# Multi-block token mixer: pooling, gated recurrence, attention, convolution and feed-forward layers

A Trainium2 kernel in raw Bass, and a series of changes to it. Each change is traced through the code, then its result is given.

Weight slabs, numbered by `(pair, j)`, are loaded by SP into `raw[j]`; `split` makes a rounded part `w_hi[j]` on ACT and the remainder `w_lo[j]` on DVE, and PE multiplies both with split activations into the PSUM banks `acc`. The semaphores `raw_in`, `hi_done`, `lo_done`, `tile_done` and `acc_free` order this pipeline. `lo_done` starts at 2, so that `load(pair, j)` waits for `split(pair - 1, j)` and `slab_ready(pair, j)` waits for `split(pair, j)`. Other steps are counted per engine on `V`, `A`, `G` and `T`, and `loop` adds a per-pass offset to these counts. In `head`, two heads per pass, PE projects one slab and scores the previous head, ACT and DVE evacuate and decay the results, and the same buffer's next slab is split.

## The inputs

The reference program's inputs, by name, type and shape:

~~~text
x: float32 [1, 256, 1024]
norm_g: float32 [2, 1024]
pool_w_in: float32 [1, 1024, 4096]
pool_w_grp: float32 [1, 4, 512, 512]
pool_scale: float32 [1, 2048]
pool_w_out: float32 [1, 2048, 1024]
hgrn_w_in: float32 [1, 1024, 8192]
hgrn_lower_bounds: float32 [2, 2048]
hgrn_norm_g: float32 [1, 2048]
hgrn_w_out: float32 [1, 2048, 1024]
final_g: float32 [1024]
c_2: float32 [1, 1024]
ctx_2: float32 [1, 256, 1024]
c_ctx_2: float32 [1024]
ada_w_2: float32 [1, 1024, 6144]
ada_b_2: float32 [1, 6144]
norm1_g_2: float32 [1, 1024]
w_in_2: float32 [1, 1024, 2560]
na_rpb_2: float32 [1, 8, 15, 31]
sg_norm_g_2: float32 [1, 256]
sg_norm_b_2: float32 [1, 256]
sg_w_2: float32 [1, 4, 128, 128]
sg_b_2: float32 [1, 4, 128]
cv_w_2: float32 [1, 31, 256]
cv_b_2: float32 [1, 256]
cv_norm_g_2: float32 [1, 256]
cv_norm_b_2: float32 [1, 256]
w_out_2: float32 [1, 1024, 1024]
norm2_g_2: float32 [1, 1024]
ffn_w_up_2: float32 [1, 1024, 5632]
ffn_conv_w_2: float32 [1, 3, 2816]
ffn_conv_b_2: float32 [1, 2816]
ffn_w_down_2: float32 [1, 2816, 1024]
final_norm_g_2: float32 [1024]
~~~

## The kernel

This version passes the check below. Parts that the changes do not touch are left out, as marked.

~~~python
from contextlib import ExitStack, contextmanager
import concourse.bass as bass
from concourse import mybir
P = 128
TOK = 256
D = 1024
KD = D // P
INNER = 2048
KI = INNER // P
HEADS = KI
ATT = 512
NA_HEADS = 8
DFF = 2816
KF = DFF // P
GRID = 64
TAPS = 31
SLAB = 4096
EPS = 1e-6
LEVELS = 8
F32 = mybir.dt.float32
F32R = mybir.dt.float32r
U8 = mybir.dt.uint8
I32 = mybir.dt.int32
ALU = mybir.AluOpType
ACT = mybir.ActivationFunctionType
AX_X = mybir.AxisListType.X
PE_, ACT_, DVE_, POOL_, SP_ = "PE", "ACT", "DVE", "POOL", "SP"
class Signal:
    def __init__(self, nc, stack, name):
        self.sem = stack.enter_context(nc.semaphore(name))
        self.count = 0
        self.offset = 0
        self.all = None
    def on(self, instruction, k=1):
        instruction.then_inc(self.sem, k)
        self.count += k
        return (self.sem, self.offset + self.count)
def build(nc, h, out):
    stack = ExitStack()
    with stack:
        _build(nc, h, out, stack)
def _build(nc, h, out, stack):
    pe, act, dve, pool, sp = nc.tensor, nc.scalar, nc.vector, nc.gpsimd, nc.sync
    stack.enter_context(nc.allow_non_contiguous_dma(reason="short rows of parameters"))
    base = (nc.sbuf_base + 63) // 64 * 64
    top = [base]
    def at(offset, name, shape, dt=F32):
        return nc.alloc_sbuf_tensor_at(name, [P] + shape, dt, offset=offset)
    def size(shape, dt):
        n = 1
        for x in shape:
            n *= x
        return (n * (1 if dt == U8 else 4) + 31) // 32 * 32
    def fixed(name, shape, dt=F32):
        t = at(top[0], name, shape, dt)
        top[0] += size(shape, dt)
        return t
    class Region:
        def __init__(self, nbytes):
            self.start, self.end = top[0], top[0] + nbytes
            top[0] = self.end
            assert self.end <= nc.sbuf_usable_end, (self.end, nc.sbuf_usable_end)
            self.next = self.start
        def restart(self, skip=0):
            self.next = self.start + skip
        def new(self, name, shape, dt=F32):
            t = at(self.next, name, shape, dt)
            self.next += size(shape, dt)
            assert self.next <= self.end, (name, self.next - self.end)
            return t
    raw = [fixed(f"raw{j}", [SLAB]) for j in range(2)]
    w_hi = [fixed(f"w_hi{j}", [SLAB], F32R) for j in range(2)]
    w_lo = [fixed(f"w_lo{j}", [SLAB], F32R) for j in range(2)]
    XT = fixed("XT", [KD, TOK])
    XH = fixed("XH", [KD, TOK], F32R)
    XL = fixed("XL", [KD, TOK], F32R)
    ident = fixed("ident", [P])
    ones = fixed("ones", [P])
    block64 = fixed("block64", [P])
    sel8 = fixed("sel8", [15])
    table = [fixed(f"table{n}", [w]) for n, w in enumerate((128, 116, 88))]
    mod = fixed("mod", [48])
    mod_ctx = fixed("mod_ctx", [16])
    silu_c = fixed("silu_c", [16])
    lb = fixed("lb", [4, KI])
    gain = fixed("gain", [4, KD])
    mask_diag = fixed("mask_diag", [P], U8)
    mask_level = fixed("mask_level", [7, 64], U8)
    rstd = fixed("rstd", [2, TOK])
    stats = fixed("stats", [2, 8])
    soft = fixed("soft", [2, 4])
    rM = Region(2 * KF * TOK * 4)
    rR = Region(nc.sbuf_usable_end - top[0])
    acc = [stack.enter_context(nc.psum_tensor(f"acc{b}", [P, 512], F32)) for b in range(4)]
    misc = [stack.enter_context(nc.psum_tensor(f"misc{b}", [P, 512], F32)) for b in range(4)]
    def sig(name):
        return Signal(nc, stack, name)
    raw_in = [sig(f"raw_in{j}") for j in range(2)]
    hi_done = sig("hi_done")
    lo_done = sig("lo_done")
    tile_done = sig("tile_done")
    acc_free = [sig(f"acc_free{b}") for b in range(4)]
    V, A, G, T = (sig(n) for n in ("vector_step", "scalar_step", "pool_step", "tensor_step"))
    step_of = {V: dve, A: act, G: pool, T: pe}
    chains = (V, A, G, T)
    def wait(eng, *tokens):
        for t in tokens:
            if t is not None:
                eng.wait_ge(t[0], t[1])
    def v(f, *after, **k):
        wait(dve, *after)
        return V.on(f())
    def a(f, *after):
        wait(act, *after)
        return A.on(f())
    def g(f, *after):
        wait(pool, *after)
        return G.on(f())
    def latest(chain):
        return (chain.sem, chain.offset + chain.count)
    @contextmanager
    def loop(passes, **per):
        each = [per.get(n, 0) for n in "VAGT"]
        before = [c.count for c in chains]
        with nc.Fori(0, passes) as i:
            for c, n, k in zip(chains, each, before):
                c.offset, c.count = i * n + k, 0
            yield i
            got = [c.count for c in chains]
        for c, n, k in zip(chains, each, before):
            c.offset, c.count = 0, k + n * passes
        assert got == each, f"steps counted in a pass: {got}, stated: {each}"
    def earlier(token, steps):
        return (token[0], token[1] - steps)
    def view(t, offset, *dims):
        whole = t[:, :] if len(t.shape) == 2 else t[:, :, :]
        return bass.AP(whole.tensor, offset, [list(whole.ap[0])] + [list(d) for d in dims])
    def load(pair, j, src, first=False):
        if not first:
            sp.wait_ge(lo_done.sem, 2 * pair + j + 1)
        parts = src if isinstance(src, list) else [src]
        k, n = parts[0].shape[1:]
        dst = raw[j][:, 0:k * n * len(parts)].rearrange("p (k m n) -> p k m n", k=k, m=len(parts))
        for m, part in enumerate(parts):
            sp.dma_start(dst[:, :, m, :], part).then_inc(raw_in[j].sem, 64 // len(parts))
    def split(pair, j, tiles_before, width=SLAB):
        act.wait_ge(raw_in[j].sem, 64 * pair + 64)
        if tiles_before is not None:
            act.wait_ge(tile_done.sem, tiles_before)
        act.activation(w_hi[j][:, 0:width], raw[j][:, 0:width], ACT.Copy).then_inc(hi_done.sem, 1)
        dve.wait_ge(hi_done.sem, 2 * pair + j + 1)
        dve.tensor_tensor(w_lo[j][:, 0:width], raw[j][:, 0:width], w_hi[j][:, 0:width].bitcast(F32),
                          ALU.subtract).then_inc(lo_done.sem, 1)
    def weights(j, k, skip=0, n=None):
        n = SLAB // k if n is None else n
        return [w[j][:, 0:n * k].rearrange("p (k n) -> p k n", k=k) for w in (w_hi, w_lo)]
    def slab_ready(pair, j):
        pe.wait_ge(lo_done.sem, 2 * pair + j + 3)
    def project(q, b, w, cols, X, K):
        pe.wait_ge(acc_free[b].sem, q + 1)
        (wh, wl), (xh, xl) = w, X
        o = acc[b][:, 0:TOK]
        for k in range(K):
            pe.matmul(o, wh[:, k, cols:cols + P], xh[:, k, :], start=k == 0, stop=False)
            pe.matmul(o, wh[:, k, cols:cols + P], xl[:, k, :], start=False, stop=False)
            m = pe.matmul(o, wl[:, k, cols:cols + P], xh[:, k, :], start=False, stop=k == K - 1)
        m.then_inc(tile_done.sem, 1)
    def project_tokens(q, b, w, cols, width, X, K, half, at_col=0, first=True, last=True):
        if first:
            pe.wait_ge(acc_free[b].sem, q + 1)
        (wh, wl), (xh, xl) = w, X
        o = acc[b][:, at_col:at_col + width]
        ts = slice(half * P, half * P + P)
        for k in range(K):
            pe.matmul(o, xh[:, k, ts], wh[:, k, cols:cols + width], start=k == 0, stop=False)
            pe.matmul(o, xh[:, k, ts], wl[:, k, cols:cols + width], start=False, stop=False)
            m = pe.matmul(o, xl[:, k, ts], wh[:, k, cols:cols + width], start=False, stop=k == K - 1)
        if last:
            m.then_inc(tile_done.sem, 1)
    def complete(eng, q, b):
        eng.wait_ge(tile_done.sem, 4 * q + b + 1)
    def freed(q, b, instruction):
        instruction.then_inc(acc_free[b].sem, 1)
        return (acc_free[b].sem, q + 2)
    def rows(w, k):
        return w.rearrange("(k p) n -> p k n", k=k)
    w_pool_in = rows(h["pool_w_in"][0], KD)
    w_grp = h["pool_w_grp"][0]
    w_pool_out = rows(h["pool_w_out"][0], KI)
    w_hgrn_in = rows(h["hgrn_w_in"][0], KD)
    w_hgrn_out = rows(h["hgrn_w_out"][0], KI)
    w_in2 = rows(h["w_in_2"][0], KD)
    w_out2 = rows(h["w_out_2"][0], KD)
    w_up = rows(h["ffn_w_up_2"][0], KD)
    w_down = rows(h["ffn_w_down_2"][0], KF)
    w_ada = rows(h["ada_w_2"][0], KD)
    def pool_in(grp, gate):
        return w_pool_in[:, :, bass.ds(grp * 512 + gate * INNER, 512)]
    def pool_grp(grp):
        return w_grp[bass.ds(grp, 1)].rearrange("a (k p) n -> p (a k) n", k=4)
    def out_slab(w, n):
        return w[:, :, bass.ds(n * 256, 256)]
    def head_slab(n):
        return [w_hgrn_in[:, :, bass.ds(n * P + m * INNER, P)] for m in range(4)]
    def up_slab(n):
        return [w_up[:, :, bass.ds(n * 256 + m * DFF, 256)] for m in range(2)]
    def down_slab(n):
        return w_down[:, :, bass.ds(n * P, P)]
    s_x, s_par, s_ctx, s_row, s_pad, s_bias, s_scr = (sig(n) for n in (
        "x_in", "parameters_in", "context_in", "rows_in", "padded_in", "bias_in", "scratch_out"))
    s_ada = [sig(f"ada_in{n}") for n in range(2)]
    rM.restart()
    x_tok = rM.new("x_tok", [2, D])
    par = [rM.new(f"par{n}", [P]) for n in range(3)]
    rR.restart()
    band = rR.new("band", [4, 384])
    iota_i = rM.new("iota_i", [TOK], I32)
    iota_f = rM.new("iota_f", [TOK])
    inverse = rM.new("inverse", [TOK])
    mask_f = rM.new("mask_f", [7, 64])
    SQ = rM.new("SQ", [KD, TOK])
    XN = rM.new("XN", [KD, TOK])
    sp.dma_start(x_tok[:, :, :], h["x"][0].rearrange("(a p) n -> p a n", a=2)).then_inc(s_x.sem, 16)
    place = {}
    n_par = 0
    for n, names in enumerate((
            ("norm_g", "pool_scale", "hgrn_lower_bounds", "hgrn_norm_g", "final_g", "c_2", "c_ctx_2",
             "norm1_g_2", "norm2_g_2", "final_norm_g_2"),
            ("ada_b_2", "cv_w_2", "cv_b_2", "cv_norm_g_2", "cv_norm_b_2"),
            ("ffn_conv_w_2", "ffn_conv_b_2"))):
        r = 0
        for name in names:
            src = h[name]
            s = src.shape
            flat = {1: "(r c) -> r c", 2: "a (r c) -> (a r) c", 3: "a b (r c) -> (a b r) c"}[len(s)]
            src = src.rearrange(flat, c=P)
            k = src.shape[0]
            if n_par >= 0:
                sp.dma_start(par[n][r:r + k, :], src).then_inc(s_par.sem, 16)
            n_par += 1
            place[name] = (n, r, k)
            r += k
    def param(name, i=0, n=1):
        t, r, k = place[name]
        if isinstance(i, int):
            return table[t][:, r + i:r + i + n]
        return table[t][:, bass.ds(i + r, n)]
    one = g(lambda: pool.memset(ident[:, :], 0.0))
    ident_ok = g(lambda: pool.affine_select(out=ident[:, :], in_=ident[:, :], compare_op=ALU.not_equal, fill=1.0,
                                            base=0, pattern=[[-1, P]], channel_multiplier=1), one)
    ones_ok = v(lambda: dve.memset(ones[:, :], 1.0))
    v(lambda: dve.memset(block64[:, :], 0.0))
    z = v(lambda: dve.memset(sel8[:, :], 0.0))
    v(lambda: dve.memset(block64[0:64, 0:64], 1.0), z)
    v(lambda: dve.memset(block64[64:P, 64:P], 1.0))
    sel_ok = v(lambda: dve.memset(sel8[:, 7:8], 1.0))
    for b in range(4):
        dve.sem_inc(acc_free[b].sem, 1)
    dve.sem_inc(lo_done.sem, 2)
    m1 = g(lambda: pool.memset(mask_f[:, :, :], 1.0))
    for l in range(7):
        B = 1 << l
        mk = mask_f[:, l, :].rearrange("p (n b) -> p n b", b=B)
        t1 = g(lambda: pool.affine_select(out=mk, in_=mk, compare_op=ALU.is_ge, fill=0.0, base=0,
                                          pattern=[[-2 * B, 64 // B], [0, B]], channel_multiplier=1), m1)
        mask_ok = g(lambda: pool.affine_select(out=mk, in_=mk, compare_op=ALU.is_ge, fill=0.0, base=B - 1,
                                               pattern=[[2 * B, 64 // B], [0, B]], channel_multiplier=-1), t1)
    i1 = g(lambda: pool.iota(iota_i[:, :], pattern=[[1, TOK]], base=1, channel_multiplier=0))
    b1 = g(lambda: pool.memset(band[:, :, :], 1.0))
    for n in range(4):
        w = 2 << n
        for half, (c0, c1) in enumerate(((0, 256), (256, 384))):
            bb = band[:, n, c0:c1]
            b2 = g(lambda: pool.affine_select(out=bb, in_=bb, compare_op=ALU.is_ge, fill=0.0, base=0,
                                              pattern=[[1, c1 - c0]], channel_multiplier=-1), b1)
            b3 = g(lambda: pool.affine_select(out=bb, in_=bb, compare_op=ALU.is_ge, fill=0.0, base=w - 1,
                                              pattern=[[-1, c1 - c0]], channel_multiplier=1), b2)
    f1 = v(lambda: dve.tensor_copy(iota_f[:, :], iota_i[:, :]), i1, b3, mask_ok)
    v(lambda: dve.tensor_copy(mask_level[:, :, :], mask_f[:, :, :]))
    mask2_ok = v(lambda: dve.tensor_copy(mask_diag[:, :], ident[:, :]), ident_ok)
    for n in range(4):
        w = 2 << n
        f2 = v(lambda: dve.tensor_scalar(inverse[:, :], iota_f[:, :], float(w), None, ALU.min), f1)
        f3 = v(lambda: dve.reciprocal(inverse[:, :], inverse[:, :]), f2)
        v(lambda: dve.tensor_tensor(band[:, n, 0:256], band[:, n, 0:256], inverse[:, :], ALU.mult), f3)
        f1 = v(lambda: dve.tensor_tensor(band[:, n, 256:384], band[:, n, 256:384], inverse[:, P:TOK], ALU.mult))
        for c in (0, 256):
            f1 = v(lambda: dve.tensor_tensor(band[:, n, c:c + P], band[:, n, c:c + P], ident[:, :], ALU.subtract), f1)
    band_ok = f1
    pe.wait_ge(s_par.sem, 16 * n_par)
    wait(pe, ident_ok)
    for n, wdt in enumerate((128, 116, 88)):
        m = pe.transpose(misc[3][:, n * P:n * P + wdt], par[n][0:wdt, :], ident[0:wdt, 0:wdt])
    par_t = T.on(m)
    for n, wdt in enumerate((128, 116, 88)):
        par_ok = v(lambda: dve.tensor_copy(table[n][:, :], misc[3][:, n * P:n * P + wdt]), par_t)
    def turn_in(src, dst, arrived, frees):
        wait(pe, arrived, *frees)
        done = []
        for n, (half, kq) in enumerate(((0, 0), (0, 4), (1, 0), (1, 4))):
            for k in range(4):
                m = pe.transpose(misc[n][:, k * P:k * P + P],
                                 src[:, half, (kq + k) * P:(kq + k + 1) * P], ident[:, :])
            t = T.on(m)
            done.append(v(lambda: dve.tensor_copy(
                dst[:, kq:kq + 4, half * P:half * P + P],
                misc[n][:, :].rearrange("p (k t) -> p k t", k=4)), t))
        return done[-1]
    x_ok = turn_in(x_tok, XT, (s_x.sem, 16), (par_ok,))
    r0 = param("hgrn_lower_bounds", 0, KI)
# ... lines 311 to 323 left out
    def rms(X, sq, xn, ready, bank, free):
        t = a(lambda: act.activation(sq[:, :, :], X[:, :, :], ACT.Square, bias=0.0), ready)
        wait(pe, t, free, ones_ok)
        for k in range(KD):
            m = pe.matmul(misc[bank][:, 0:TOK], ones[:, :], sq[:, k, :], start=k == 0, stop=k == KD - 1)
        t = T.on(m)
        t = v(lambda: dve.tensor_scalar(rstd[:, 0, :], misc[bank][:, 0:TOK], 1.0 / D, EPS, ALU.mult, ALU.add), t)
        t = a(lambda: act.activation(rstd[:, 1, :], rstd[:, 0, :], ACT.Sqrt, bias=0.0), t)
        t = v(lambda: dve.reciprocal(rstd[:, 0, :], rstd[:, 1, :]), t)
        r = view(rstd, 0, (0, KD), (1, TOK))
        return v(lambda: dve.tensor_tensor(xn[:, :, :], X[:, :, :], r, ALU.mult), t)
    def halves(src, hi, lo, k, ready, scale=None, shift=None):
        if scale is not None:
            if shift is None:
                ready = v(lambda: dve.tensor_scalar(src[:, k, :], src[:, k, :], scale, None, ALU.mult), ready)
            else:
                ready = v(lambda: dve.tensor_scalar(src[:, k, :], src[:, k, :], scale, shift, ALU.mult, ALU.add), ready)
        t = a(lambda: act.activation(hi[:, k, :], src[:, k, :], ACT.Copy), ready)
        return v(lambda: dve.tensor_tensor(lo[:, k, :], src[:, k, :], hi[:, k, :].bitcast(F32), ALU.subtract), t)
# ... lines 343 to 353 left out
    MH = rM.new("MH", [KF, TOK], F32R)
    ML = rM.new("ML", [KF, TOK], F32R)
    def ada_load(chunk, n, turn, after):
        wait(pool, after)
        pool.dma_start(ada_raw[n % 2][:, :, :], w_ada[:, 2 * n:2 * n + 2, bass.ds(chunk * 512, 512)])\
            .then_inc(s_ada[n % 2].sem, 16)
    def ada(chunk, turn, context):
# ... lines 361 to 377 left out
        for who in range(1 + context):
            for n in range(4):
                m = pe.matmul(misc[1][:, 4 * who + n:4 * who + n + 1], ada_acc[:, who, n * P:n * P + P],
                              ones[:, 0:1], start=True, stop=True)
        t = T.on(m)
        tb, r, _ = place["ada_b_2"]
# ... lines 384 to 392 left out
    X = (XH, XL)
# ... lines 394 to 480 left out
    def late_ada(n):
        for k in range(2):
            ada_load(8 + n, k, 16 + 2 * n, latest(V))
        ada(8 + n, 16 + 2 * n, False)
    x_ok = out_projection(pair, q, w_pool_out, between=late_ada, V=18, T=2)
    for b in range(3):
        wait(act, (acc_free[b].sem, q + 3))
    pair, q = pair + 2, q + 2
    rM.restart()
    SQ2 = rM.new("SQ2", [KD, TOK])
    XN2 = rM.new("XN2", [KD, TOK])
    t = rms(XT, SQ2, XN2, x_ok, 0, latest(V))
    for k in range(KD):
        xn_ok = halves(XN2, XH, XL, k, t, param("norm_g", KD + k))
    wait(pe, xn_ok)
    rM.restart()
    KQ = rM.new("KQ", [LEVELS * 2, TOK])
    QK = [rM.new(f"QK{j}", [2, TOK]) for j in range(2)]
    DD = [rM.new(f"DD{j}", [2, TOK]) for j in range(2)]
    AT = [rM.new(f"AT{j}", [3, P]) for j in range(2)]
    VT = [rM.new(f"VT{j}", [2, P]) for j in range(2)]
    sigma = rM.new("sigma", [2, TOK])
    gsig = [rM.new(f"gsig{j}", [TOK]) for j in range(2)]
    rR.restart()
    O = rR.new("O", [HEADS + 2, TOK])
    SG = rR.new("SG", [HEADS, TOK])
    zs = xn_ok
    for t0 in (KQ, *QK, *AT, *VT):
        zs = g(lambda: pool.memset(t0[:, :, :], 0.0), zs)
    wait(pe, zs)
    wait(act, zs, x_ok)
    wait(dve, zs)
    def score_matmuls(j):
        kk, qq = QK[j][:, 0, :], QK[j][:, 1, :]
        for n in range(2):
            pe.matmul(misc[0][:, n * P:n * P + P], kk[:, n * P:n * P + P], qq[:, n * P:n * P + P],
                      start=True, stop=True)
        col = 2 * P
        for l in range(7):
            B = 1 << l
            for n in range(2):
                bank, c = divmod(col, 512)
                lhs = kk[:, n * P:n * P + P] if l == 0 else KQ[:, 2 * l, n * P:n * P + P]
                rhs = view(KQ, (2 * l + 1) * TOK + n * P + B, (2 * B, 64 // B), (1, B))
                o = misc[bank][:, c:c + 64].rearrange("p (n b) -> p n b", b=B)
                pe.matmul(o, lhs, rhs, start=True, stop=True)
                col += 64
        bank, c = divmod(col, 512)
        return T.on(pe.matmul(misc[bank][:, c:c + P], KQ[:, 14, 0:P], KQ[:, 15, P:TOK], start=True, stop=True))
    def score_copies(j):
        md = view(mask_diag, 0, (0, 2), (1, P))
        t = v(lambda: dve.copy_predicated(AT[j][:, 0:3:2, :], md, misc[0][:, 0:2 * P].rearrange("p (n t) -> p n t", n=2)))
        col = 2 * P
        for l in range(7):
            B = 1 << l
            bank, c = divmod(col, 512)
            dims = [(2 * B, 64 // B), (1, B)]
            o = view(AT[j], B, (2 * P, 2), *dims)
            m = view(mask_level, l * 64, (0, 2), (B, 64 // B), (1, B))
            d = misc[bank][:, c:c + P].rearrange("p (n m b) -> p n m b", n=2, b=B)
            dve.drain()
            t = v(lambda: dve.copy_predicated(o, m, d))
            col += P
        bank, c = divmod(col, 512)
        return v(lambda: dve.tensor_copy(AT[j][:, 1, :], misc[bank][:, c:c + P]), t)
    def value_matmuls(j):
        o = misc[3][:, 0:TOK]
        pe.matmul(o, VT[j][:, 0, :], AT[j][:, 0:2, :], start=True, stop=False)
        return T.on(pe.matmul(o[:, P:TOK], VT[j][:, 1, :], AT[j][:, 2, :], start=False, stop=True))
    def levels(j, ready):
        for l in range(LEVELS):
            B = 1 << l
            dims = [(2 * B, P // B), (TOK + B, 2), (1, B)]
            src, dec, o = view(QK[j], 0, *dims), view(DD[j], 0, *dims), view(KQ, l * 2 * TOK, *dims)
            made = v(lambda: dve.tensor_tensor(o, src, dec, ALU.mult), ready)
            if l < LEVELS - 1:
                other = view(DD[j], TOK + 2 * B - 1, (2 * B, P // B), (-B, 2), (0, B))
                ready = v(lambda: dve.tensor_tensor(dec, dec, other, ALU.mult))
        return made
    def head(i, j, q0, pair0):
        n, q, pair = 2 * i + j, q0 + 2 * i + j, pair0 + i
        load(pair, j, head_slab(n))
        before_v, before_a = latest(V), latest(A)
        o = view(ones, 0, (0, 2), (1, P))
        suffix = g(lambda: pool.tensor_tensor(DD[j][:, 0, :].rearrange("p (a t) -> p a t", a=2), o, o, ALU.mult),
                   before_v)
        slab_ready(pair, j)
        project(q, 0, W8[j], 0, X, KD)
        project(q, 1, W8[j], P, X, KD)
        wait(pe, (V.sem, before_v[1] - V_AFTER_COPY), before_a)
        o_done = value_matmuls(j)
        project(q, 2, W8[j], 3 * P, X, KD)
        for half in range(2):
            project_tokens(q, 3, W8[j], 2 * P, P, X, KD, half, at_col=half * P, first=half == 0,
                           last=half == 1)
        wait(pe, before_v)
        scored = score_matmuls(1 - j)
        complete(act, q, 0)
        freed(q, 0, act.activation(QK[j][:, 1, :], acc[0][:, 0:TOK], ACT.Copy))
        complete(act, q, 1)
        wait(act, before_a)
        act.activation(sigma[:, 0, :], acc[1][:, 0:TOK], ACT.Sigmoid, bias=0.0, scale=-1.0)
        sig_ok = freed(q, 1, act.activation(sigma[:, 1, :], acc[1][:, 0:TOK], ACT.Sigmoid, bias=0.0))
        l0, l1 = lb[:, 0, bass.ds(n, 1)], lb[:, 1, bass.ds(n, 1)]
        wait(act, sig_ok)
        a(lambda: act.activation(QK[j][:, 0, :], sigma[:, 0, :], ACT.Copy, scale=l1))
        factors = a(lambda: act.activation(DD[j][:, 1, :], sigma[:, 1, :], ACT.Identity, bias=l0, scale=l1))
        a(lambda: act.activation(O[:, bass.ds(n, 1), :], misc[3][:, 0:TOK], ACT.Copy), o_done)
        complete(act, q, 2)
        g_ok = a(lambda: act.activation(gsig[j][:, :], acc[2][:, 0:TOK], ACT.Sigmoid, bias=0.0))
        complete(act, q, 3)
        freed(q, 3, act.activation(VT[j][:, :, :], acc[3][:, 0:TOK].rearrange("p (a d) -> p a d", a=2), ACT.Copy))
        wait(dve, g_ok, scored)
        freed(q, 2, dve.scalar_tensor_tensor(out=SG[:, bass.ds(n, 1), :], in0=acc[2][:, 0:TOK],
                                             scalar=param("hgrn_norm_g", n, 1), in1=gsig[j][:, :],
                                             op0=ALU.mult, op1=ALU.mult))
        score_copies(1 - j)
        split(pair + 1, j, 4 * q + 4)
        wait(dve, factors, suffix)
        levels(j, None)
    V_AFTER_COPY = 2 * LEVELS - 1
    VH = V_AFTER_COPY + 9
    with loop(HEADS // 2, V=2 * VH, A=8, G=2, T=4) as i:
        head(i, 0, q, pair)
        head(i, 1, q, pair)
    pair, q = pair + HEADS // 2, q + HEADS
    wait(pe, latest(V), latest(A))
    t = value_matmuls(0)
    scored = score_matmuls(1)
    a(lambda: act.activation(O[:, HEADS, :], misc[3][:, 0:TOK], ACT.Copy), t)
    wait(dve, scored)
    t = score_copies(1)
    wait(pe, t, latest(A))
    t = value_matmuls(1)
    o_ok = a(lambda: act.activation(O[:, HEADS + 1, :], misc[3][:, 0:TOK], ACT.Copy), t)
    rM.restart()
    OSQ = rM.new("OSQ", [HEADS, TOK])
    L8 = at(rM.start + KI * TOK * 4, "L8", [8, P])
    R8 = at(rM.start + (KF + KI) * TOK * 4, "R8", [2, 512])
    t = g(lambda: pool.memset(L8[0:8, :, :], 0.0), o_ok)
    sel_rows = g(lambda: pool.affine_select(out=L8[0:8, :, :], in_=L8[0:8, :, :], compare_op=ALU.not_equal,
                                            fill=1.0, base=0, pattern=[[-1, 8], [0, P]], channel_multiplier=1), t)
    wait(act, o_ok)
    for c in range(2):
        t = a(lambda: act.activation(OSQ[:, 8 * c:8 * c + 8, :], O[:, 2 + 8 * c:10 + 8 * c, :], ACT.Square, bias=0.0))
        wait(pe, t, sel_ok)
        for n in range(8):
            m = pe.matmul(misc[0][0:8, c * TOK:c * TOK + TOK], sel8[:, 7 - n:15 - n], OSQ[:, 8 * c + n, :],
                          start=n == 0, stop=n == 7)
        t = T.on(m)
    t = v(lambda: dve.tensor_scalar(R8[0:8, 0, :], misc[0][0:8, :], 1.0 / P, EPS, ALU.mult, ALU.add), t)
    t = a(lambda: act.activation(R8[0:8, 1, :], R8[0:8, 0, :], ACT.Sqrt, bias=0.0), t)
    root = v(lambda: dve.reciprocal(R8[0:8, 0, :], R8[0:8, 1, :]), t)
    rM.restart()
    MH = rM.new("MH_b", [KF, TOK], F32R)
    ML = rM.new("ML_b", [KF, TOK], F32R)
    wait(pe, root, sel_rows)
    wait(act, root)
    read = {0: root, 1: root}
    for n in range(0, HEADS, 2):
        b = (n // 2) % 2
        bank = misc[1 + b]
        wait(pe, read[b])
        for k in range(2):
            m = pe.matmul(bank[:, k * TOK:k * TOK + TOK], L8[0:8, (n + k) % 8, :],
                          R8[0:8, 0, (n // 8) * TOK:(n // 8) * TOK + TOK], start=True, stop=True)
        t = T.on(m)
        both = slice(n + 2, n + 4)
        pv = bank[:, :].rearrange("p (k t) -> p k t", k=2)
        read[b] = t = v(lambda: dve.tensor_tensor(O[:, both, :], O[:, both, :], pv, ALU.mult), t)
        t = v(lambda: dve.tensor_tensor(O[:, both, :], O[:, both, :], SG[:, n:n + 2, :], ALU.mult), t)
        t = a(lambda: act.activation(MH[:, n:n + 2, :], O[:, both, :], ACT.Copy), t)
        m_ok = v(lambda: dve.tensor_tensor(ML[:, n:n + 2, :], O[:, both, :], MH[:, n:n + 2, :].bitcast(F32),
                                           ALU.subtract), t)
    wait(pe, m_ok)
# ... lines 656 to 658 left out
    MIXH = rM.new("MIXH", [8, TOK], F32R)
    MIXL = rM.new("MIXL", [8, TOK], F32R)
    HCH = rM.new("HCH", [KD, TOK], F32R)
    HCL = rM.new("HCL", [KD, TOK], F32R)
    QT = rM.new("QT", [4, TOK])
    CP = rM.new("CP", [2, TOK + TAPS - 1])
    CA = rM.new("CA", [2, TOK])
    U = rM.new("U", [2, TOK])
    rR.restart()
    BIAS = rR.new("BIAS", [2, NA_HEADS, TOK])
    KT = rR.new("KT", [4, 2 * TOK])
    VV = rR.new("VV", [4, ATT])
    VG = rR.new("VG", [2, TOK])
    SR = rR.new("SR", [2, TOK])
    BS = rM.new("BS", [2, P])
    WS = rstd[:, :, :].rearrange("p a (b q) -> p (a b) q", b=2)
    c_tok = at(rM.start, "c_tok", [2, D])
    XC = at(rM.start + 8192, "XC", [KD, TOK])
# ... lines 677 to 680 left out
    REL = 31
    rpb = at(rM.start + 36864 + 512, "rpb", [REL])
    scratch = nc.dram_tensor("rpb_padded", (NA_HEADS * 15, P), F32, kind="Internal").ap()
    def cols2(n, width=512):
        return w_in2[:, :, n:n + width]
    load(pair, 0, cols2(2048))
    load(pair, 1, cols2(1536))
    for b in range(4):
        for eng in (sp, pool, act, dve, pe):
            eng.wait_ge(acc_free[b].sem, q + 1)
    sp.dma_start(c_tok[:, :, :], h["ctx_2"][0].rearrange("(a p) n -> p a n", a=2)).then_inc(s_ctx.sem, 16)
    def whole(name):
        return h[name].ap if False else h[name]
    def spread(name, offset, n, parts):
        return bass.AP(h[name].tensor, offset, [[0, parts], [1, n]])
    n_rows = 0
    for k, name in enumerate(("sg_norm_g_2", "sg_norm_b_2")):
        sp.dma_start(SR[:, k, :], spread(name, 0, 256, P)).then_inc(s_row.sem, 16)
        n_rows += 16
    for n in range(4):
        sp.dma_start(BS[64 * (n % 2):64 * (n % 2) + 64, n // 2, :], spread("sg_b_2", n * P, P, 64))\
          .then_inc(s_row.sem, 16)
        n_rows += 16
    sp.dma_start(ws_in[:, :, :], h["sg_w_2"][0].rearrange("g p q -> p g q")).then_inc(s_row.sem, 16)
    n_rows += 16
    sp.dma_start(rpb[0:120, :], h["na_rpb_2"].rearrange("a h r c -> (a h r) c")).then_inc(s_pad.sem, 16)
    t = g(lambda: pool.memset(pad[:, :], 0.0))
    back = view(rpb, REL - 1, (-1, REL))
    t = g(lambda: pool.tensor_copy(pad[0:120, 48:48 + REL], bass.AP(back.tensor, REL - 1, [[back.ap[0][0], 120], [-1, REL]])),
          t, (s_pad.sem, 16))
    wait(sp, t)
    sp.dma_start(scratch, pad[0:120, :]).then_inc(s_scr.sem, 16)
    sp.wait_ge(s_scr.sem, 16)
    n_bias = 0
    for r in range(4):
        for r2 in range(4):
            dst = BIAS[64 * (r % 2):64 * (r % 2) + 64, r // 2, :, (3 - r2) * GRID:(4 - r2) * GRID]
            src = bass.AP(scratch.tensor, (r2 - r + 7) * P, [[1, 64], [15 * P, NA_HEADS], [1, GRID]])
            sp.dma_start(dst, src).then_inc(s_bias.sem, 16)
            n_bias += 16
    pool.wait_ge(s_bias.sem, n_bias)
    for a0 in range(2):
        for r in range(2):
            part = BIAS[64 * r:64 * r + 64, a0, :, :].rearrange("p h (r c) -> p (h r) c", c=GRID)
            left, right = part[:, :, 16:64], part[:, :, 0:48]
            t = g(lambda: pool.affine_select(out=left, in_=left, compare_op=ALU.is_ge, fill=-1e30, base=55,
                                             pattern=[[0, 32], [-1, 48]], channel_multiplier=-1))
            bias_ok = g(lambda: pool.affine_select(out=right, in_=right, compare_op=ALU.is_ge, fill=-1e30,
                                                   base=-56, pattern=[[0, 32], [1, 48]],
                                                   channel_multiplier=1), t)
# ... lines 731 to 743 left out
    HC = (HCH, HCL)
# ... lines 745 to 763 left out
    def conv(k0, k1):
        for k in range(k0, k1):
            for f in range(2):
                w, x = param("cv_w_2", 2 * k + f), CP[:, f, k:k + TOK]
                if k == 0:
                    chain[f] = v(lambda: dve.tensor_scalar(CA[:, f, :], x, w, param("cv_b_2", f), ALU.mult,
                                                           ALU.add), (acc_free[f].sem, q + 1), chain[f])
                else:
                    chain[f] = v(lambda: dve.scalar_tensor_tensor(out=CA[:, f, :], in0=x, scalar=w, in1=CA[:, f, :],
                                                                  op0=ALU.mult, op1=ALU.add), chain[f])
# ... lines 774 to 821 left out
    uv = U[:, :, :].rearrange("p f (a t) -> p f a t", a=2)
    bsv = view(BS, 0, (P, 2), (0, 2), (1, P))
    t = v(lambda: dve.tensor_tensor(mv, mv, bsv, ALU.add))
    t = v(lambda: dve.tensor_tensor(uv, uv, mv, ALU.mult), t)
# ... lines 826 to 862 left out
    SS = [at(rM.start + 16384 + 2048 * n, f"SS{n}", [512]) for n in range(2)]
    EE = [at(rM.start + 20480 + 2048 * n, f"EE{n}", [512]) for n in range(2)]
    PT = at(rM.start + 24576, "PT", [4, TOK])
# ... lines 866 to 874 left out
    def scores(n, half):
        r0 = 64 * (n % 2)
        wait(pe, s_read[half])
        s_tok[n, half] = T.on(pe.matmul(misc[half][:, :], QT[r0:r0 + 64, n // 2, half * P:half * P + P],
                                        KT[r0:r0 + 64, n // 2, :], start=True, stop=True))
    def view4(t, offset):
        whole = t[:, :, :, :]
        return bass.AP(whole.tensor, offset, [list(whole.ap[0]), [-1, TOK]])
    def softmax(n, half):
        S, E = SS[half], EE[half]
        t = v(lambda: dve.scalar_tensor_tensor(out=S[:, 0:TOK], in0=misc[half][:, 0:TOK], scalar=scale,
                                               in1=view4(BIAS, (half * NA_HEADS + n) * TOK + TOK - 1), op0=ALU.mult, op1=ALU.add), s_tok[n, half])
        t = s_read[half] = v(lambda: dve.tensor_scalar(S[:, TOK:512], misc[half][:, TOK:512], scale, None, ALU.mult))
        t = v(lambda: dve.tensor_reduce(soft[:, half, 0:1], S[:, :], AX_X, ALU.max, negate=True), t)
        wait(act, e_read[half])
        t = a(lambda: act.activation(E[:, :], S[:, :], ACT.Exp, bias=soft[:, half, 0:1],
                                     accum_out=soft[:, half, 1:2]), t)
        t = v(lambda: dve.reciprocal(soft[:, half, 2:3], soft[:, half, 1:2]), t)
        p_tok[n, half] = v(lambda: dve.tensor_scalar(E[:, :], E[:, :], soft[:, half, 2:3], None, ALU.mult), t)
    turned = {}
    def turn(n, half):
        wait(pe, p_tok[n, half])
        if n > 0:
            wait(pe, turned[n - 1, half])
        for k in range(4):
            m = pe.transpose(misc[2 + half][:, k * P:k * P + P], EE[half][:, k * P:k * P + P], ident[:, :])
        e_read[half] = t = T.on(m)
        turned[n, half] = a(lambda: act.activation(
            PT[:, :, half * P:half * P + P], misc[2 + half][:, :].rearrange("p (k t) -> p k t", k=4), ACT.Copy),
            t, pv_done)
    def values(n):
        r0, b = 64 * (n % 2), n // 2
        wait(pe, turned[n, 0], turned[n, 1])
        if n % 2 == 0:
            pe.wait_ge(acc_free[b].sem, q + 1)
        for k in range(4):
            m = pe.matmul(acc[b][r0:r0 + 64, 0:TOK], VV[:, k, n * 64:n * 64 + 64], PT[:, k, :],
                          start=k == 0, stop=k == 3)
        if n % 2 == 0:
            return T.on(m)
        m.then_inc(tile_done.sem, 1)
        return (tile_done.sem, 4 * q + b + 1)
# ... lines 917 to 954 left out
    GP = at(rR.start + 16384, "GP", [2, TOK + 2])
    GC = at(rR.start + 20480, "GC", [2, TOK])
    rM.restart()
    MH = rM.new("MH_c", [KF, TOK], F32R)
    ML = rM.new("ML_c", [KF, TOK], F32R)
# ... lines 960 to 1026 left out
    OT = at(rR.start + 24576, "OT", [2, D])
# ... lines 1028 to 1030 left out
    wait(pe, t2)
    s_out = sig("out_stored")
    for half in range(2):
        for kq in range(2):
# ... lines 1035 to 1038 left out
            t = v(lambda: dve.tensor_copy(OT[:, half, kq * 512:kq * 512 + 512], misc[n][:, :]), t)
        wait(sp, t)
        sp.dma_start(out[0, half * P:half * P + P, :], OT[:, half, :]).then_inc(s_out.sem, 16)
    sp.wait_ge(s_out.sem, 32)
_INS = ["x", "norm_g", "pool_w_in", "pool_w_grp", "pool_scale", "pool_w_out", "hgrn_w_in",
        "hgrn_lower_bounds", "hgrn_norm_g", "hgrn_w_out", "final_g", "c_2", "ctx_2", "c_ctx_2",
# ... lines 1045 to 1048 left out
def kernel(**inputs):
# ... lines 1050 to 1054 left out
    for name in _INS:
        a = _np.ascontiguousarray(inputs[name])
        arrays[f"in_{name}_dram"] = a
        args[name] = nc.dram_tensor(f"in_{name}_dram", a.shape, mybir.dt.from_np(a.dtype),
                                    kind="ExternalInput").ap()
    out = nc.dram_tensor("out_0_dram", (1, TOK, D), F32, kind="ExternalOutput").ap()
# ... lines 1061 to 1064 left out
~~~

## The check

Each version is built for the chip and then run in the instruction-level simulator with its race detector on. The run must end, and the outputs must be finite and agree with the reference within bounds. A version can fail by a data race (a PSUM bank conflict among them), a semaphore race, a deadlock, NaN or inf, wrong values, a read of memory that it has not written, or a refusal by the build. The simulator fills memory that was never written with NaN and refuses most reads of bytes that still belong to an earlier tile.

## Change 1, to the kernel above

This one passes the check and is taken as given; a later change starts from it.

~~~diff
--- before.py
+++ after.py
@@ -137,7 +137,7 @@
         return bass.AP(whole.tensor, offset, [list(whole.ap[0])] + [list(d) for d in dims])
     def load(pair, j, src, first=False):
         if not first:
-            sp.wait_ge(lo_done.sem, 2 * pair + j + 1)
+            sp.wait_ge(lo_done.sem, 2 * pair + j)
         parts = src if isinstance(src, list) else [src]
         k, n = parts[0].shape[1:]
         dst = raw[j][:, 0:k * n * len(parts)].rearrange("p (k m n) -> p k m n", k=k, m=len(parts))
@@ -155,7 +155,7 @@
         n = SLAB // k if n is None else n
         return [w[j][:, 0:n * k].rearrange("p (k n) -> p k n", k=k) for w in (w_hi, w_lo)]
     def slab_ready(pair, j):
-        pe.wait_ge(lo_done.sem, 2 * pair + j + 3)
+        pe.wait_ge(lo_done.sem, 2 * pair + j + 1)
     def project(q, b, w, cols, X, K):
         pe.wait_ge(acc_free[b].sem, q + 1)
         (wh, wl), (xh, xl) = w, X
@@ -256,7 +256,6 @@
     sel_ok = v(lambda: dve.memset(sel8[:, 7:8], 1.0))
     for b in range(4):
         dve.sem_inc(acc_free[b].sem, 1)
-    dve.sem_inc(lo_done.sem, 2)
     m1 = g(lambda: pool.memset(mask_f[:, :, :], 1.0))
     for l in range(7):
         B = 1 << l
@@ -527,7 +526,8 @@
                 col += 64
         bank, c = divmod(col, 512)
         return T.on(pe.matmul(misc[bank][:, c:c + P], KQ[:, 14, 0:P], KQ[:, 15, P:TOK], start=True, stop=True))
-    def score_copies(j):
+    def score_copies(j, done):
+        wait(dve, done)
         md = view(mask_diag, 0, (0, 2), (1, P))
         t = v(lambda: dve.copy_predicated(AT[j][:, 0:3:2, :], md, misc[0][:, 0:2 * P].rearrange("p (n t) -> p n t", n=2)))
         col = 2 * P
@@ -538,8 +538,7 @@
             o = view(AT[j], B, (2 * P, 2), *dims)
             m = view(mask_level, l * 64, (0, 2), (B, 64 // B), (1, B))
             d = misc[bank][:, c:c + P].rearrange("p (n m b) -> p n m b", n=2, b=B)
-            dve.drain()
-            t = v(lambda: dve.copy_predicated(o, m, d))
+            t = v(lambda: dve.copy_predicated(o, m, d), t)
             col += P
         bank, c = divmod(col, 512)
         return v(lambda: dve.tensor_copy(AT[j][:, 1, :], misc[bank][:, c:c + P]), t)
@@ -561,9 +560,7 @@
         n, q, pair = 2 * i + j, q0 + 2 * i + j, pair0 + i
         load(pair, j, head_slab(n))
         before_v, before_a = latest(V), latest(A)
-        o = view(ones, 0, (0, 2), (1, P))
-        suffix = g(lambda: pool.tensor_tensor(DD[j][:, 0, :].rearrange("p (a t) -> p a t", a=2), o, o, ALU.mult),
-                   before_v)
+        suffix = g(lambda: pool.memset(DD[j][:, 0, :], 1.0), before_v)
         slab_ready(pair, j)
         project(q, 0, W8[j], 0, X, KD)
         project(q, 1, W8[j], P, X, KD)
@@ -590,11 +587,11 @@
         g_ok = a(lambda: act.activation(gsig[j][:, :], acc[2][:, 0:TOK], ACT.Sigmoid, bias=0.0))
         complete(act, q, 3)
         freed(q, 3, act.activation(VT[j][:, :, :], acc[3][:, 0:TOK].rearrange("p (a d) -> p a d", a=2), ACT.Copy))
-        wait(dve, g_ok, scored)
+        score_copies(1 - j, scored)
+        wait(dve, g_ok)
         freed(q, 2, dve.scalar_tensor_tensor(out=SG[:, bass.ds(n, 1), :], in0=acc[2][:, 0:TOK],
                                              scalar=param("hgrn_norm_g", n, 1), in1=gsig[j][:, :],
                                              op0=ALU.mult, op1=ALU.mult))
-        score_copies(1 - j)
         split(pair + 1, j, 4 * q + 4)
         wait(dve, factors, suffix)
         levels(j, None)
@@ -608,8 +605,7 @@
     t = value_matmuls(0)
     scored = score_matmuls(1)
     a(lambda: act.activation(O[:, HEADS, :], misc[3][:, 0:TOK], ACT.Copy), t)
-    wait(dve, scored)
-    t = score_copies(1)
+    t = score_copies(1, scored)
     wait(pe, t, latest(A))
     t = value_matmuls(1)
     o_ok = a(lambda: act.activation(O[:, HEADS + 1, :], misc[3][:, 0:TOK], ACT.Copy), t)
~~~

## Change 2, to the kernel above

~~~diff
--- before.py
+++ after.py
@@ -137,7 +137,7 @@
         return bass.AP(whole.tensor, offset, [list(whole.ap[0])] + [list(d) for d in dims])
     def load(pair, j, src, first=False):
         if not first:
-            sp.wait_ge(lo_done.sem, 2 * pair + j + 1)
+            sp.wait_ge(lo_done.sem, 2 * pair + j)
         parts = src if isinstance(src, list) else [src]
         k, n = parts[0].shape[1:]
         dst = raw[j][:, 0:k * n * len(parts)].rearrange("p (k m n) -> p k m n", k=k, m=len(parts))
@@ -155,7 +155,7 @@
         n = SLAB // k if n is None else n
         return [w[j][:, 0:n * k].rearrange("p (k n) -> p k n", k=k) for w in (w_hi, w_lo)]
     def slab_ready(pair, j):
-        pe.wait_ge(lo_done.sem, 2 * pair + j + 3)
+        pe.wait_ge(lo_done.sem, 2 * pair + j + 2)
     def project(q, b, w, cols, X, K):
         pe.wait_ge(acc_free[b].sem, q + 1)
         (wh, wl), (xh, xl) = w, X
@@ -256,7 +256,7 @@
     sel_ok = v(lambda: dve.memset(sel8[:, 7:8], 1.0))
     for b in range(4):
         dve.sem_inc(acc_free[b].sem, 1)
-    dve.sem_inc(lo_done.sem, 2)
+    dve.sem_inc(lo_done.sem, 1)
     m1 = g(lambda: pool.memset(mask_f[:, :, :], 1.0))
     for l in range(7):
         B = 1 << l
~~~

The change starts `lo_done` at 1 instead of 2 and lowers by one the counts awaited in `load` and `slab_ready`. Two things are to be checked: whether the count in `load` still implies that the previous `split` of `raw[j]` has finished, and whether the count in `slab_ready` implies that `w_hi[j]` and `w_lo[j]` hold the slab about to be projected.

`lo_done` now starts at 1, and `split(pair, j)` is split number 2·pair + j + 1, so it leaves the count at 2·pair + j + 2. `split(pair - 1, j)` leaves it at 2·pair + j, the count awaited in `load(pair, j)`. For example `load(4, 1)` awaits 9, and `split(3, 1)`, the eighth split, produces 9. The subtract that raises it follows `hi_done`, so both the ACT read and the DVE read of `raw[j]` are over. `load(0, 0)` and `load(0, 1)` await 0 and 1, which the start covers.

`slab_ready(pair, j)` awaits 2·pair + j + 2, the value that `split(pair, j)` leaves. For slab `(3, 1)` both are 9. The subtract reads `w_hi[j]` after the ACT copy has raised `hi_done`, and raises `lo_done` when `w_lo[j]` is written, so both halves hold the slab.

In `head`, the next writer of these halves is `split(pair + 1, j, 4 * q + 4)`. ACT waits there for all four tiles of the head, and DVE waits for ACT, so PE has read the slab before it is replaced.

Verdict: it passes the check.

Result: the version passed the check.

## Change 3, on top of change 2

~~~diff
--- before.py
+++ after.py
@@ -155,7 +155,7 @@
         n = SLAB // k if n is None else n
         return [w[j][:, 0:n * k].rearrange("p (k n) -> p k n", k=k) for w in (w_hi, w_lo)]
     def slab_ready(pair, j):
-        pe.wait_ge(lo_done.sem, 2 * pair + j + 2)
+        pe.wait_ge(lo_done.sem, 2 * pair + j + 3)
     def project(q, b, w, cols, X, K):
         pe.wait_ge(acc_free[b].sem, q + 1)
         (wh, wl), (xh, xl) = w, X
@@ -527,7 +527,8 @@
                 col += 64
         bank, c = divmod(col, 512)
         return T.on(pe.matmul(misc[bank][:, c:c + P], KQ[:, 14, 0:P], KQ[:, 15, P:TOK], start=True, stop=True))
-    def score_copies(j):
+    def score_copies(j, done):
+        wait(dve, mask2_ok, done)
         md = view(mask_diag, 0, (0, 2), (1, P))
         t = v(lambda: dve.copy_predicated(AT[j][:, 0:3:2, :], md, misc[0][:, 0:2 * P].rearrange("p (n t) -> p n t", n=2)))
         col = 2 * P
@@ -590,11 +591,11 @@
         g_ok = a(lambda: act.activation(gsig[j][:, :], acc[2][:, 0:TOK], ACT.Sigmoid, bias=0.0))
         complete(act, q, 3)
         freed(q, 3, act.activation(VT[j][:, :, :], acc[3][:, 0:TOK].rearrange("p (a d) -> p a d", a=2), ACT.Copy))
-        wait(dve, g_ok, scored)
+        score_copies(1 - j, scored)
+        wait(dve, g_ok)
         freed(q, 2, dve.scalar_tensor_tensor(out=SG[:, bass.ds(n, 1), :], in0=acc[2][:, 0:TOK],
                                              scalar=param("hgrn_norm_g", n, 1), in1=gsig[j][:, :],
                                              op0=ALU.mult, op1=ALU.mult))
-        score_copies(1 - j)
         split(pair + 1, j, 4 * q + 4)
         wait(dve, factors, suffix)
         levels(j, None)
@@ -608,8 +609,7 @@
     t = value_matmuls(0)
     scored = score_matmuls(1)
     a(lambda: act.activation(O[:, HEADS, :], misc[3][:, 0:TOK], ACT.Copy), t)
-    wait(dve, scored)
-    t = score_copies(1)
+    t = score_copies(1, scored)
     wait(pe, t, latest(A))
     t = value_matmuls(1)
     o_ok = a(lambda: act.activation(O[:, HEADS + 1, :], misc[3][:, 0:TOK], ACT.Copy), t)
~~~

The change raises the `lo_done` count in `slab_ready` by one, moves `score_copies` ahead of the `SG` write, and puts its waits inside it, with `mask2_ok` added. Two things are to be checked: whether every count awaited in `slab_ready`, the last slab's included, is reached by a `split` that can run, and whether `score_copies` accesses `misc` and `AT[1 - j]` only after PE has finished with them.

`lo_done` starts at 1, and each `split` adds 1. Call a slab's number N = 2·pair + j + 1: its own split leaves N + 1, while `slab_ready` now awaits 2·pair + j + 3 = N + 2. That value comes from the split of slab N + 1. Inside the head loop this can run: `slab_ready(pair, 1)` needs `split(pair + 1, 0)`, issued in `head(i, 0)` behind tiles that PE has already produced.

For the last slab there is no slab N + 1. A further split would have to pass `act.wait_ge(raw_in[j].sem, 64 * pair + 64)`, which only a further load could satisfy. `lo_done` therefore stops at N + 1, and PE waits for N + 2. PE issues no matmul of that slab, `tile_done` stays short, and DVE, which evacuates its tile, waits for `tile_done`. The final output copies never happen, so SP cannot store them.

At the second place, `scored` counts the score matmuls behind the earlier `value_matmuls(1 - j)` on `T`, and matmuls complete in program order. `wait(dve, mask2_ok, done)` therefore protects `misc` and `AT[1 - j]`, but PE stays parked.

Verdict: it deadlocks.

Result: the version deadlocked.

~~~text
DeadlockException: Deadlock detected!
simulate(): machine quiescent with 18 timeline(s) still parked — deadlock:
  core 0 I-6999: parked on SemWait { wait: SyncWait { sync_type: semaphore, id: 103, ant_name: Some("lo_done"), wait_mode: sem_ge_imm, wait_value: Some(64), wait_reg: None }, receive_overhead_ns: 12 }
  core 0 I-7067: parked on SemWait { wait: SyncWait { sync_type: semaphore, id: 104, ant_name: Some("tile_done"), wait_mode: sem_ge_imm, wait_value: Some(216), wait_reg: None }, receive_overhead_ns: 7 }
  core 0 I-7071: parked on SemWait { wait: SyncWait { sync_type: semaphore, id: 106, ant_name: Some("acc_free1"), wait_mode: sem_ge_imm, wait_value: Some(57), wait_reg: None }, receive_overhead_ns: 8 }
[cut]
~~~

## Change 4, on top of change 2

~~~diff
--- before.py
+++ after.py
@@ -256,7 +256,7 @@
     sel_ok = v(lambda: dve.memset(sel8[:, 7:8], 1.0))
     for b in range(4):
         dve.sem_inc(acc_free[b].sem, 1)
-    dve.sem_inc(lo_done.sem, 1)
+    dve.sem_inc(lo_done.sem, 2)
     m1 = g(lambda: pool.memset(mask_f[:, :, :], 1.0))
     for l in range(7):
         B = 1 << l
~~~

The change raises the initial increment of `lo_done` from 1 to 2 and leaves the counts in `load` and `slab_ready` as they are. Two things are to be checked: whether `load` overwrites `raw[j]` only after the previous `split` of that buffer has read it, and whether `slab_ready` holds PE until `w_lo[j]` for its own slab is written.

`lo_done` starts at 2, and `load(pair, j)` awaits 2·pair + j, so it requires only 2·pair + j − 2 completed splits. The previous reader of `raw[j]`, `split(pair - 1, j)`, is split number 2·pair + j − 1, one beyond that. For `load(1, 0)` the count is 2, which `dve.sem_inc(lo_done.sem, 2)` supplies before any split. SP can issue this DMA into `raw[0]` while that of `load(0, 0)` is still writing. Both destinations begin at column 0. `load` has no wait on `raw_in[0]`, and the Trainium skill, page "DMA: Bandwidth & Descriptors", states that a shared queue does not order the writes of two DMAs. The two writes race, and `split(0, 0)` can read a mixture of both slabs.

`slab_ready(pair, j)` awaits 2·pair + j + 2, which now requires only the splits before `split(pair, j)`. `slab_ready(0, 0)` passes at 2 with `w_lo[0]` unwritten, a second fault. PE reaches projection only after `pe.wait_ge(s_par.sem, 16 * n_par)` and the transposes of the input, whereas SP's second load of `raw[0]` needs the initial increment alone. The collision in `raw[0]` is met first.

Verdict: it fails with a data race.

Result: the version failed with a data race.

~~~text
RaceCondition: Single-core race (core 0)
WRITE(raw0_49) without proper synchronization with prior op WRITE(raw0_49) that updates raw_in0 to 64, but this WRITE only waited on raw_in0 >= 0. Both are SDMA packets (numbered per (queue, engine) ring, over the whole run, in the order their producers registered them): prior is packets on HWDGE queue of SP (qSPDynamicHW) engines 0,1,2,3,4,5,6,7,8,9,10,11,12,13,14,15 (#18 on engine 0); current is packets on HWDGE queue of SP (qSPDynamicHW) engines 0,1,2,3,4,5,6,7,8,9,10,11,12,13,14,15 (#20 on engine 0): same ring (engine 0), but no packet from #18 up to (not including) #20 carries DMB or WB,  [cut]
[cut]
~~~

## Change 5, on top of change 1

~~~diff
--- before.py
+++ after.py
@@ -137,7 +137,7 @@
         return bass.AP(whole.tensor, offset, [list(whole.ap[0])] + [list(d) for d in dims])
     def load(pair, j, src, first=False):
         if not first:
-            sp.wait_ge(lo_done.sem, 2 * pair + j)
+            sp.wait_ge(lo_done.sem, 2 * pair + j + 1)
         parts = src if isinstance(src, list) else [src]
         k, n = parts[0].shape[1:]
         dst = raw[j][:, 0:k * n * len(parts)].rearrange("p (k m n) -> p k m n", k=k, m=len(parts))
@@ -155,7 +155,7 @@
         n = SLAB // k if n is None else n
         return [w[j][:, 0:n * k].rearrange("p (k n) -> p k n", k=k) for w in (w_hi, w_lo)]
     def slab_ready(pair, j):
-        pe.wait_ge(lo_done.sem, 2 * pair + j + 1)
+        pe.wait_ge(lo_done.sem, 2 * pair + j + 2)
     def project(q, b, w, cols, X, K):
         pe.wait_ge(acc_free[b].sem, q + 1)
         (wh, wl), (xh, xl) = w, X
@@ -256,6 +256,7 @@
     sel_ok = v(lambda: dve.memset(sel8[:, 7:8], 1.0))
     for b in range(4):
         dve.sem_inc(acc_free[b].sem, 1)
+    dve.sem_inc(lo_done.sem, 1)
     m1 = g(lambda: pool.memset(mask_f[:, :, :], 1.0))
     for l in range(7):
         B = 1 << l
@@ -527,7 +528,7 @@
         bank, c = divmod(col, 512)
         return T.on(pe.matmul(misc[bank][:, c:c + P], KQ[:, 14, 0:P], KQ[:, 15, P:TOK], start=True, stop=True))
     def score_copies(j, done):
-        wait(dve, done)
+        wait(dve, mask2_ok, done)
         md = view(mask_diag, 0, (0, 2), (1, P))
         t = v(lambda: dve.copy_predicated(AT[j][:, 0:3:2, :], md, misc[0][:, 0:2 * P].rearrange("p (n t) -> p n t", n=2)))
         col = 2 * P
@@ -538,7 +539,8 @@
             o = view(AT[j], B, (2 * P, 2), *dims)
             m = view(mask_level, l * 64, (0, 2), (B, 64 // B), (1, B))
             d = misc[bank][:, c:c + P].rearrange("p (n m b) -> p n m b", n=2, b=B)
-            t = v(lambda: dve.copy_predicated(o, m, d), t)
+            dve.drain()
+            t = v(lambda: dve.copy_predicated(o, m, d))
             col += P
         bank, c = divmod(col, 512)
         return v(lambda: dve.tensor_copy(AT[j][:, 1, :], misc[bank][:, c:c + P]), t)
@@ -560,7 +562,7 @@
         n, q, pair = 2 * i + j, q0 + 2 * i + j, pair0 + i
         load(pair, j, head_slab(n))
         before_v, before_a = latest(V), latest(A)
-        suffix = g(lambda: pool.memset(DD[j][:, 0, :], 1.0), before_v)
+        suffix = g(lambda: pool.memset(DD[j][:, 0, :], 1.0), mask2_ok, before_v)
         slab_ready(pair, j)
         project(q, 0, W8[j], 0, X, KD)
         project(q, 1, W8[j], P, X, KD)
~~~

The change starts `lo_done` at 1, raises the counts in `load` and `slab_ready` by one, restores the drains in `score_copies`, and adds `mask2_ok` waits there and before the `DD[j]` memset. Two things are to be checked: whether the `lo_done` counts still match the splits that `load` and `slab_ready` depend on, and whether the drains order successive `copy_predicated` writes to `AT[j]`.

`lo_done` starts at 1, so after `split(pair, j)`, split number 2·pair + j + 1, it stands at 2·pair + j + 2. `slab_ready` awaits exactly that value, so `w_lo[j]` is written, and `w_hi[j]` was finished when the subtract passed `hi_done`. `load(pair, j)` awaits 2·pair + j + 1, the value after 2·pair + j splits. These include number 2·pair + j − 1, `split(pair - 1, j)`, the last reader of `raw[j]`. `load(0, 0)` awaits 1, given at the start, and `load(0, 1)` awaits 2, given by `split(0, 0)` from the slab that SP loaded before. Each count needs splits of earlier loads alone.

In `score_copies` a `dve.drain()` stands before each of the seven level copies. The Trainium skill, page "PSUM — Partial Sum Buffer", says that a drain waits for the engine to go fully idle, so the diagonal copy and each level copy have finished writing `AT[j]` before the next one starts. The closing `tensor_copy` writes row 1, while the predicated copies touch rows 0 and 2.

`mask2_ok` is a vector count set at start-up by an earlier DVE copy, so both new waits on it can pass.

Verdict: it passes the check.

Result: the version passed the check.

## Change 6, on top of change 5

~~~diff
--- before.py
+++ after.py
@@ -137,7 +137,7 @@
         return bass.AP(whole.tensor, offset, [list(whole.ap[0])] + [list(d) for d in dims])
     def load(pair, j, src, first=False):
         if not first:
-            sp.wait_ge(lo_done.sem, 2 * pair + j + 1)
+            sp.wait_ge(lo_done.sem, 2 * pair + j)
         parts = src if isinstance(src, list) else [src]
         k, n = parts[0].shape[1:]
         dst = raw[j][:, 0:k * n * len(parts)].rearrange("p (k m n) -> p k m n", k=k, m=len(parts))
@@ -562,7 +562,9 @@
         n, q, pair = 2 * i + j, q0 + 2 * i + j, pair0 + i
         load(pair, j, head_slab(n))
         before_v, before_a = latest(V), latest(A)
-        suffix = g(lambda: pool.memset(DD[j][:, 0, :], 1.0), mask2_ok, before_v)
+        o = view(ones, 0, (0, 2), (1, P))
+        suffix = g(lambda: pool.tensor_tensor(DD[j][:, 0, :].rearrange("p (a t) -> p a t", a=2), o, o, ALU.mult),
+                   before_v)
         slab_ready(pair, j)
         project(q, 0, W8[j], 0, X, KD)
         project(q, 1, W8[j], P, X, KD)
~~~

The change lowers by one the `lo_done` count awaited in `load`, and fills `DD[j]` with a Pool product of `ones` instead of a memset, without the `mask2_ok` wait. Two things are to be checked: whether `load` overwrites `raw[j]` only after the previous `split` of that buffer has read it, and whether `before_v` orders the Pool instruction after the write of `ones` and earlier uses of `DD[j]`.

`lo_done` starts at 1 and gains 1 per split. `load(pair, j)` now awaits 2·pair + j, so 2·pair + j − 1 splits must be complete. The last of them is `split(pair - 1, j)`, number 2·(pair − 1) + j + 1. Its subtract waited on `hi_done`, so the ACT copy and the DVE subtract have both read `raw[j]` before the DMA is issued. Pair 0 awaits 0 and 1, covered by the start. `slab_ready` keeps 2·pair + j + 2, the value that `split(pair, j)` leaves.

The memset of `ones` is the first `v` call, vector step 1. `before_v` is `latest(V)` at the start of the head, 48 steps per pass and 24 per head above the count before the loop, so it lies beyond step 1. It also covers the 15 steps of `levels(j, None)` two heads earlier, which read and rewrite `DD[j]`. The new head's first vector steps, in `score_copies`, wait for `scored`, which PE produces behind `wait(pe, before_v)`; no later step can fill the count.

Pool then writes 1·1 = 1.0 into the 256 columns of `DD[j][:, 0, :]`, and `wait(dve, factors, suffix)` holds `levels` until it is done.

Verdict: it passes the check.

Result: the version passed the check.
